# A change to a kernel

A Trainium2 kernel in raw Bass. Each change is traced through the code before it is run; then its result is given, and at the end why.

## The inputs

From the reference program:

~~~python
D_MODEL = 1024
BATCH = 1
SEQ = 256
DEPTH = 2
GRID_W = 64
CTX_LEN = 256
D_SSM = 512
SSM_GROUP = 16
N_SSM_GROUPS = D_SSM // SSM_GROUP
SSM_STATE = 64
D_CONV = 512
CONV_WIDTH = 31
CONV_PAD = CONV_WIDTH // 2
D_MIX = D_SSM + D_CONV
D_IN = D_SSM + 2 * D_CONV
D_FF = 2816
N_EXPERTS = 8
TOP_K = 2
D_FF_EXPERT = 2816
N_MOD = 6
EPS = 1e-6
DT_MIN = 1e-3
DT_MAX = 1e-1
kernel_name = "hybrid_s5_conformer_moe_dit"
~~~

The reference program's inputs, by name, type and shape:

~~~text
x: float32 [1, 256, 1024]
c: float32 [1, 1024]
ctx: float32 [1, 256, 1024]
c_ctx: float32 [1024]
w_ada: float32 [2, 1024, 6144]
b_ada: float32 [2, 6144]
g_pre_mix: float32 [2, 1024]
g_post_mix: float32 [2, 1024]
g_pre_ffn: float32 [2, 1024]
g_post_ffn: float32 [2, 1024]
w_in: float32 [2, 1024, 1536]
ssm_lam_re: float32 [2, 2, 32, 64]
ssm_lam_im: float32 [2, 2, 32, 64]
ssm_log_dt: float32 [2, 2, 32]
ssm_b_re: float32 [2, 2, 32, 64, 16]
ssm_b_im: float32 [2, 2, 32, 64, 16]
ssm_c_re: float32 [2, 2, 32, 16, 64]
ssm_c_im: float32 [2, 2, 32, 16, 64]
ssm_d: float32 [2, 512]
ssm_w_glu: float32 [2, 512, 512]
ssm_b_glu: float32 [2, 512]
conv_w: float32 [2, 31, 512]
conv_b: float32 [2, 512]
conv_ln_g: float32 [2, 512]
conv_ln_b: float32 [2, 512]
w_out: float32 [2, 1024, 1024]
ffn_w_gate: float32 [1, 1024, 2816]
ffn_w_up: float32 [1, 1024, 2816]
ffn_w_down: float32 [1, 2816, 1024]
moe_w_router: float32 [1, 1024, 8]
moe_b_router: float32 [1, 8]
moe_w_gate: float32 [1, 8, 1024, 2816]
moe_w_up: float32 [1, 8, 1024, 2816]
moe_w_down: float32 [1, 8, 2816, 1024]
~~~

## The kernel

This version passes the check below. Parts that the changes do not touch are left out, as marked.

~~~python
from contextlib import ExitStack
import concourse.bass as bass
from concourse import mybir
ALU = mybir.AluOpType
ACT = mybir.ActivationFunctionType
AX_X = mybir.AxisListType.X
F32 = mybir.dt.float32
I32 = mybir.dt.int32
U32 = mybir.dt.uint32
P = 128
HP = 64
TWO_PI = 6.283185307179586
# ... lines 13 to 18 left out
def hybrid_backbone(nc, x, c, ctx_in, c_ctx, w_ada, b_ada, g_pre_mix, g_post_mix, g_pre_ffn, g_post_ffn, w_in,
# ... lines 20 to 22 left out
    _, S, D = x.shape
    T = 2 * S
    L = w_ada.shape[0]
    KC = D // P
# ... lines 27 to 42 left out
    LAT = slice(S, T)
    ALL = slice(0, T)
    assert (S, D, L, DS, G, NS, GH, FN) == (256, 1024, 2, 512, 32, 64, 16, 22) and FE == FF
    with ExitStack() as stack:
        sems = {}
        def sem(name):
            if name not in sems:
                sems[name] = stack.enter_context(nc.semaphore(name))
            return sems[name]
        def sb(name, shape, dt=F32):
            return stack.enter_context(nc.sbuf_tensor(name, shape, dt))
        hT = sb("hT", [P, KC, T])
        aT = sb("aT", [P, KC, T])
# ... lines 56 to 60 left out
        ps = stack.enter_context(nc.psum_tensor("ps", [P, 8, 512], F32))
# ... lines 62 to 80 left out
        yE = view(0, [KC, T], "k t")
# ... lines 82 to 115 left out
        ones = sb("ones", [P, P])
        before = sb("before", [P, P])
        eyeh = sb("eyeh", [P, GH])
        eps_t = sb("eps_t", [P, 1])
# ... lines 120 to 138 left out
        sq = sb("sq", [P, 2, T])
        std = sb("std", [P, T])
        rstd = sb("rstd", [P, T])
# ... lines 142 to 144 left out
        gpre = std[:, 256:512].rearrange("p (d r q b) -> p d r q b", d=2, r=2, q=HQ)
        tS = sg[:, 0, :].rearrange("p (i d r x) -> p i d r x", i=2, d=2, r=2)
        dg = sb("dg", [P, 4, P])
        wr = sb("wr", [P, KC, NE])
        br = sb("br", [1, NE])
        lg = sb("lg", [P, 2, NE])
        top = sb("top", [P, 2, 8])
        topi = sb("topi", [P, 2, 8], U32)
        topf = sb("topf", [P, 2, 8])
        hot = sb("hot", [P, 2, 2, NE])
        gw = sb("gw", [P, 2, 4])
        gate = sb("gate", [P, 2, NE])
        mask = sb("mask", [P, 2, NE])
        key = sb("key", [P, NE])
        above = dg[:, 0, 0:NE * NE].rearrange("p (a e) -> p a e", a=NE)
        rank = sb("rank", [P, NE])
        cap = sb("cap", [P, NE])
        slot0 = sb("slot0", [P, NE])
        rel = sb("rel", [P, 2, NE])
        late = sb("late", [P, 2, NE])
        slot_of = sb("slot_of", [P, 2, NE])
        hotslot = dg[:, 1, 0:4 * NE].rearrange("p (i j e) -> p i j e", i=2, j=2)
        mine = sb("mine", [P, 2, 2])
        who = sb("who", [P, NE])
        who_i = sb("who_i", [P, NE], I32)
        most = sb("most", [P, 1])
        most_i = sb("most_i", [P, 1], I32)
        ssq = sb("ssq", [P, 2])
# ... lines 173 to 178 stand in the diff
        def table(h, qq, d):
            if qq == 0:
                return Fq[:, d]
            if h:
                v = work[:, 13824:14848] if d == 0 else aT[:, 2:4, :].rearrange("p k t -> p (k t)")
                return v.rearrange("p (r q x) -> p r q x", r=2, q=4)
            return F1[:, d]
        def quarter(l, h, qq):
            return 4 * l + 2 * h + (1 - qq if h else qq)
        ORDER = [0, PAD]
        for k in range(2, CW, 2):
            ORDER += [k] + ([k - 1 if k <= PAD else k + 1] if k < CW - 1 else [])
        assert sorted(ORDER) == list(range(CW))
        def exchanged(l, m):
            return aT[:, MC + m, LAT if l else ALL].rearrange("p (i t) -> p i t", t=S)
        xin = aT[:, :, :].rearrange("p k t -> p (k t)").rearrange("p (i n) -> p i n", i=4)
        def slot(n):
            return ring[:, (n % 3) * SLOT:(n % 3 + 1) * SLOT]
        def cols(w, a, b, at=0):
            return at, w.shape[0] // P, b - a, w[:, a:b].rearrange("(k p) n -> p k n", p=P)
        FU = FN // 2
        FH = KC // 2
        Sums = view(0, [2, 4, FH, P], "j s k m")
        Tsum = view(15872, [3, FH, 2, P], "n k i t")
        by_half = lambda v: v.rearrange("p (i h t) -> p i h t", i=2, h=2)
        B_of = aT[:].rearrange("p k (i h t) -> p k i h t", i=2, h=2)
        def T_of(n):
            return B_of[:, 0:FH, :, 1, :] if n == 3 else Tsum[:, {1: 0, 2: 1, 4: 2}[n]]
# ... lines 207 to 209 left out
        def carried(b, n):
            return sq[:, b % 2, 256 * n:256 * n + 256].rearrange("p (i t) -> p i t", i=2)
# ... lines 212 to 227 left out
        for l in range(L):
# ... lines 229 to 237 left out
            steps += [[cols(w_glu[l], 0, DS)]]
            used += [(f"glu_done{l}", MC)]
            at["out", l] = len(steps)
            steps += [[cols(w_out[l], 512 * i, 512 * i + 512)] for i in range(2)]
            used += [(f"y_done{4 * l + 1}", 4 * i + 4) for i in range(2)]
            if l == 0:
                add_unit(*UNITS[3])
                for i in range(FU):
                    at["ffn", i] = len(steps)
                    steps.append([cols(w, FF // 2 * h + P * i, FF // 2 * h + P * i + P, 2048 * j + 1024 * h)
                                  for j, w in enumerate((ffn_gate[0], ffn_up[0])) for h in range(2)])
                    used.append(("ffn_p", 14 * i + 14))
                at["down"] = len(steps)
                steps += [[cols(ffn_down[0], P * i, P * i + P)] for i in range(KC)]
                used += [("y_done3", i + 1) for i in range(KC)]
                add_unit(*UNITS[4])
        grouped = {at["glu", l]: w_glu[l] for l in range(L)}
        grouped.update({at["out", l] + i: w_out[l][:, 512 * i:512 * i + 512] for l in range(L) for i in range(2)})
        landed = []
        per_slot = [0, 0, 0]
        for n, s in enumerate(steps):
            per_slot[n % 3] += 16 * (len(s) if n not in grouped else MC + (grouped[n].shape[0] > DS))
            landed.append(per_slot[n % 3])
        def by_group(w, axis):
            if axis == 0:
                return w.rearrange("(h q a c) n -> h a q c n", h=2, a=2, c=GH)
            return w.rearrange("p (h q a c) -> p h a q c", h=2, a=2, c=GH)
        def weights(n, i=0):
            a, k, w, _ = steps[n][i]
            return slot(n)[:, a:a + k * w].rearrange("p (k w) -> p k w", k=k)
        def sorted_glu(l):
            return slot(at["glu", l])[:, MC * DS:2 * MC * DS].rearrange("p (k w) -> p k w", k=MC)
        def norm_cols(n):
            return LAT if n > 4 else ALL
        def streams(cs):
            return [(1, LAT)] if cs == LAT else [(0, slice(0, S)), (1, LAT)]
        flat_pad = apad[:].rearrange("p m i t -> p (m i t)")[:, 0:2 * D]
        ftok = flat_pad.rearrange("p (i n) -> p i n", i=2)
        CHUNK = [(0, 1024), (1024, 1024), (2048, 768)]
        NC = len(CHUNK)
        items = [(r, c) for p in range(NH) for c in range(NC) for r in (p, NH + p)]
        NI = len(items)
        def big(i):
            return items[i][0] < NH
        def heavy(i):
            return items[i][0] < NW
        def width(i):
            return CHUNK[items[i][1]][1]
        def parts(i):
            return 2 if big(i) else 1
        def piece(i, j):
            w = width(i)
            if heavy(i):
                return min(4, w // P - 4 * j), 512 * j, P, 4 * j
            if j:
                return 2, w // 2, TP * (w // 256), 4
            return w // 256, 0, P, 0
        def hidden(i):
            w = width(i)
            if heavy(i):
                return [(slice(0, P), 0, 0, w)]
            if not big(i):
                return [(slice(0, P), 0, 0, w // 2)]
            if w == 1024:
# ... lines 302 to 318 left out
        def wblock(n):
            n %= NBUF
            b = ring[:, 2048 * n:2048 * n + 2048] if n < 8 else \
                aT[:].rearrange("p k t -> p (k t)")[:, 2048 * (n - 8):2048 * (n - 8) + 2048]
# ... lines 323 to 432 left out
        def _(pool):
# ... lines 434 to 440 left out
            pool.memset(ones[:], 1.0).then_inc(n, 1)
            pool.memset(eps_t[:], EPS).then_inc(n, 1)
# ... lines 443 to 453 left out
            pool.affine_select(out=before[:], in_=ones[:], compare_op=ALU.is_gt, fill=0.0, base=0,
# ... lines 455 to 467 left out
        def _(act):
# ... lines 469 to 515 left out
                for k in range(k0, k1):
                    i = (l * MC + m) * CW + k
                    if i >= 8:
                        act.wait_ge(sem("tap_used"), i - 7)
                    act.activation(dgs[:, i % 8, :], eye2, ACT.Copy, scale=cwT[:, m, l * CW + ORDER[k]:l * CW + ORDER[k] + 1])\
                        .then_inc(sem("tap"), 1)
            def exchange(l, m):
                act.wait_ge(sem(f"gated{l}"), MC)
                for a in range(2):
                    to, fr = slice(HP * (1 - a), HP * (1 - a) + HP), slice(HP * a, HP * a + HP)
                    act.activation(exchanged(l, m)[to], apad[fr, m, l:2, PAD:PAD + S], ACT.Copy).then_inc(sem("exchanged"), 1)
            def sort_glu(l, k):
                n = at["glu", l]
                act.wait_ge(sem(f"ring_in{n % 3}"), landed[n])
                dst = sorted_glu(l)[:, k, :].rearrange("p (h a q c) -> p h a q c", h=2, a=2, c=GH)
                for h in range(2):
                    last = act.activation(dst[:, h], by_group(weights(n)[:, k, :], 1)[:, h], ACT.Copy)
                last.then_inc(sem("glu_sorted"), 1)
            def last_taps(l):
                for k in range(MC):
                    taps(l, 3, CW - MC + k, CW - MC + k + 1)
                    sort_glu(l, k)
            def vg_sig(l, m):
                act.wait_ge(sem(f"vg_done{l}"), m + 1)
                g = ps[:, 4 + m, S:T] if l else ps[:, 5 + 2 * (m % 2), :]
                act.activation(apad[:, m, l:2, PAD:PAD + S], g.rearrange("p (i t) -> p i t", t=S), ACT.Sigmoid)\
                    .then_inc(sem("vg_sig"), 1)
            def norm(n, src, ready):
                cs = norm_cols(n)
                for k in range(KC):
                    i = KC * n + k
                    ready(k)
                    if i >= 2:
# ... lines 549 to 554 stand in the diff
                act.activation(std[:, cs], ps[:, 6, cs], ACT.Sqrt, bias=eps_t[:, 0:1]).then_inc(sem("std_ready"), 1)
            def shift(n):
                l, i = n // 4, 3 * (n % 4 // 2)
                for k in range(KC):
                    for j, (s, cols_) in enumerate(streams(norm_cols(n))):
                        act.wait_ge(sem(f"scaled{n}"), k * len(streams(norm_cols(n))) + j + 1)
                        act.activation(aT[:, k, cols_], aT[:, k, cols_], ACT.Identity,
                                       bias=modT[:, l, KC * i + k, s:s + 1]).then_inc(sem(f"a_ready{n}"), 1)
            def conv_out(l, m):
                act.wait_ge(sem("tap_used"), (l * MC + m + 1) * CW)
                n = T - S * l
                act.activation(aT[:, MC + m, S * l:T], ps[:, 7, 0:n], ACT.Identity,
                               bias=vT[:, 72 + MC * l + m:73 + MC * l + m])
                act.activation(apad[:, m, l:2, PAD:PAD + S], ps[:, 6, 0:n].rearrange("p (i t) -> p i t", t=S), ACT.Copy)\
                    .then_inc(sem(f"conv_copied{l}"), 1)
            root(0)
            for l in range(L):
                lat = LAT if l else ALL
                n0 = 4 * l
                if l:
                    norm(n0, lambda k: hT[:, k, norm_cols(n0)], lambda k: act.wait_ge(sem("h_ready3"), k + 1))
                shift(n0)
                def copy_t1(i):
                    act.wait_ge(sem(f"u_done{l}"), i + 1)
                    act.activation(T1[:, :, i, :], ps[:, i, :].rearrange("p (g h) -> p g h", h=GH), ACT.Copy).then_inc(sem("t1_copied"), 1)
                def copy_x(h):
                    for i in range(4):
                        act.wait_ge(sem("x_done"), 4 * (2 * l + h) + i + 1)
# ... lines 583 to 598 left out
                def gelu(h):
                    act.wait_ge(sem("z_turned"), 2 * l + h + 1)
                    for a in range(2):
                        act.activation(aT[:, 2 * h + a, :].rearrange("p (b i t) -> p i b t", i=NB, t=CL),
# ... lines 603 to 650 left out
                taps(l, 1, 8, 24)
                copy_r(1, 1, R_BANKS)
                taps(l, 1, 24, CW)
                taps(l, 2, 0, 8)
                conv_out(l, 1)
                taps(l, 2, 8, CW)
                taps(l, 3, 0, 8)
                conv_out(l, 2)
                taps(l, 3, 8, CW - MC)
                last_taps(l)
                conv_out(l, 3)
                copy_yt(1)
                gelu(1)
                for m in range(MC):
                    act.wait_ge(sem("centred"), MC * l + m + 1)
                    if m >= 2:
                        act.wait_ge(sem("ln_used"), MC * l + m - 1)
                    act.activation(sq[:, m % 2, lat], aT[:, MC + m, lat], ACT.Square, scale=DS ** -0.5).then_inc(sem("ln_sq"), 1)
                act.wait_ge(sem("ln_used"), MC * l + MC)
                act.activation(std[:, lat], ps[:, 6, lat], ACT.Sqrt, bias=eps_t[:, 0:1]).then_inc(sem("ln_std"), 1)
                for m in range(MC):
                    act.wait_ge(sem(f"glu_done{l}"), m + 1)
                    if m >= 2:
                        act.wait_ge(sem("glu_used"), MC * l + m - 1)
                    act.activation(sg[:, m % 2, lat], ps[:, m, lat], ACT.Sigmoid,
                                   bias=vT[:, 64 + MC * l + m:65 + MC * l + m]).then_inc(sem("glu_sig"), 1)
                for m in range(MC):
                    act.wait_ge(sem("ln_scaled"), MC * l + m + 1)
# ... lines 679 to 685 stand in the diff
                    for b in range(2 * FU):
                        if b >= 2:
                            act.wait_ge(sem("ffn_c"), 7 * b - 7)
                        for i, n in enumerate((1, 5)):
                            act.wait_ge(sem("ffn_p"), made(b, n))
                            act.activation(carried(b, i), product(n), ACT.Copy).then_inc(sem("ffn_t"), 1)
                        if b % 2 == 0:
# ... lines 693 to 699 stand in the diff
                    .then_inc(sem("ftok_copied"), 1)
            act.wait_ge(sem("top2"), 1)
            act.activation(gw[:, :, 1:2], gw[:, :, 0:1], ACT.Exp).then_inc(sem("gate_exp"), 1)
            for i in range(4):
                act.wait_ge(sem("htok_turned"), i + 1)
                act.activation(htok[:, i // 2, 512 * (i % 2):512 * (i % 2) + 512], ps[:, i, :], ACT.Copy)\
                    .then_inc(sem("htok_copied"), 1)
            act.wait_ge(sem("gain_rows"), 1)
            act.activation(arow.rearrange("p (b n) -> p b n", b=2), ps[:, 6:8, :], ACT.Copy).then_inc(sem("arow_copied"), 1)
            def experts(ph):
                b0, t0, i0, p0 = ph * n_blocks, ph * n_parts, ph * NI, ph * NH
                for k in range(KC):
                    act.wait_ge(sem("gathered"), KC * ph + k + 1)
                    b = 2 * (k % 4)
                    act.activation(xg[:, k, :], ps[:, b:b + 2, :].rearrange("p b n -> p (b n)")[:, 0:NSLOTS], ACT.Copy)\
                        .then_inc(sem("moved"), 1)
                for i in range(4):
                    act.wait_ge(sem("gates_turned"), 5 * ph + i + 1)
                    act.activation(Gt[:, 4 * (i // 2):4 * (i // 2) + 4, P * (i % 2):P * (i % 2) + P],
                                   ps[:, i, :].rearrange("p (r s) -> p r s", r=4), ACT.Copy).then_inc(sem("moved"), 1)
                act.wait_ge(sem("gates_turned"), 5 * ph + 5)
                act.activation(Gt[:, NE:NE + NW, :].rearrange("p r (t s) -> p t r s", t=2),
                               ps[:, 4, :].rearrange("p (t r s) -> p t r s", t=2, r=NW), ACT.Copy).then_inc(sem("moved"), 1)
                def copy_turned(i):
                    for j in range(parts(i)):
                        act.wait_ge(sem("h_turned"), t0 + turned[i] - parts(i) + j + 1)
                        if i >= 2:
                            act.wait_ge(sem("block_used"), b0 + down_end[i - 2])
# ... lines 728 to 760 left out
            act.activation(who[:, 0:1], eps_t[:], ACT.Sqrt)
# ... lines 762 to 766 left out
            act.activation(rms[:], ssq[:], ACT.Sqrt, bias=eps_t[:, 0:1]).then_inc(sem("rms_ready"), 1)
        @block.tensor
        def _(pe):
            def mm(o, lhs, rhs, start=True, stop=True):
                return pe.matmul(o, lhs, rhs, start=start, stop=stop)
# ... lines 772 to 799 left out
                if l:
                    pe.wait_ge(sem("std_ready"), 3)
                for i in range(2):
                    for j in range(4):
                        last = turn(ps[:, 6 + i, P * j:P * j + P], Craw[:, i, j, :])
                    last.then_inc(sem("c_turned"), 1)
            def turn_in(l, h, qq, banks):
                n = quarter(l, h, qq)
                pe.wait_ge(sem("f_ready"), n + 1)
                if n:
                    pe.wait_ge(sem("w_copied"), 4 * n)
                for i in range(4):
                    if banks[i] in banks[0:i]:
                        pe.wait_ge(sem("w_copied"), 4 * n + 1 + banks.index(banks[i]))
                    for q in range(4):
                        last = turn(ps[:, banks[i], P * q:P * q + P], table(h, qq, i // 2)[:, i % 2, q, :])
                    last.then_inc(sem("w_turned"), 1)
            def respond(l, h, qq, banks):
                n = 4 * l + 2 * h + qq
                if n:
                    pe.wait_ge(sem("r_copied"), 4 * n)
                pe.wait_ge(sem("b_spread"), 16 * l + 16 if h else 4 * (n + 1))
                pe.wait_ge(sem("out_table"), 2 * (2 * l + h) + qq + 1)
                for d in range(2):
                    for q in range(4):
                        for r in range(2):
                            for a in range(2):
                                rows = slice(HP * a, HP * a + HP)
# ... lines 828 to 836 stand in the diff
            pe.wait_ge(sem("par"), 9)
            def modulation(n, b, bank):
                if n is None:
                    pe.wait_ge(sem("early_in"), 16)
                    w = early
                else:
                    step_in(n)
                    w = weights(n)
                w = w.rearrange("p k (m j r) -> p k j m r", j=4, r=32)
                for i in range(2):
                    for j in range(4):
                        last = mm(ps[32 * j:32 * j + 32, bank, :], sc[:, 2 * b + i, :], w[:, i, j],
                                  b == 0 and i == 0, b == BLOCKS - 1 and i == 1)
                last.then_inc(sem("ada_done"), 1)
            pe.wait_ge(sem("x_copied"), KC)
            modulation(at["ada", 0, 0, 0], 0, 7)
            norm(0)
            for b in range(1, BLOCKS):
                modulation(at["ada", 0, 0, b] if b < BLOCKS - 1 else None, b, 7)
            pe.wait_ge(sem("mod"), 1)
            placed = {(0, 0): {9: (0, 1, 0), 12: (0, 1, 1), 20: (0, 1, 2), 30: (0, 1, 3)},
                      (0, 1): {20: (0, 2, 0), 30: (0, 2, 1)}, (0, 2): {20: (0, 2, 2), 30: (0, 2, 3)},
                      (1, 0): {20: (1, 2, 0), 30: (1, 2, 1)}, (1, 1): {12: (1, 2, 2), 30: (1, 2, 3)}}
            def conv(l, m, k0=0, k1=CW):
                if k0 == 0:
                    pe.wait_ge(sem(f"gated{l}"), MC)
                    if m:
                        pe.wait_ge(sem(f"conv_copied{l}"), m)
                rows = [slice(HP * a, HP * a + HP) for a in range(2)]
                even, odd = [ps[:, b, 0:T - S * l].rearrange("p (i t) -> p i t", t=S) for b in (7, 6)]
                for s in range(k0, k1):
                    k, i = ORDER[s], (l * MC + m) * CW + s
                    pe.wait_ge(sem("tap"), i + 1)
                    if k % 2 == 0:
                        for a in range(2):
                            last = mm(even[rows[a]], dgs[rows[a], i % 8, :], apad[rows[a], m, l:2, k:k + S], k == 0, k == CW - 1)
                    else:
# ... lines 874 to 876 left out
                        for a in range(2):
                            last = mm(odd[rows[1 - a], :, lo:hi], dgs[rows[a], i % 8, :],
# ... lines 879 to 883 left out
            def strassen_in():
                def make(b, n, lhs, rhs):
                    if b == 0 and n >= 4:
                        pe.wait_ge(sem("ffn_tokens"), {5: 1, 6: 2, 7: 3, 4: 4}[n])
                    if b:
                        taken = {2: 1, 6: 2, 3: 3, 7: 5, 4: 7}
                        pe.wait_ge(*(sem("ffn_c"), 7 * b - 7 + taken[n]) if n in taken else
                                   (sem("ffn_t"), 2 * b - 2 + (1, 5).index(n) + 1))
                    for k in range(FH):
                        if b == 0 and n <= 2:
                            pe.wait_ge(sem("a_ready2"), 2 * (k if n == 1 else FH + k) + 2)
                        last = mm(product(n), lhs(k), rhs(k), k == 0, k == FH - 1)
                    last.then_inc(sem("ffn_p"), 1)
                for b in range(2 * FU):
                    i, j = b // 2, b % 2
                    if j == 0:
                        step_in(at["ffn", i])
                    a1, a2 = weights(at["ffn", i], 2 * j), weights(at["ffn", i], 2 * j + 1)
                    s1, s2, s3, s4 = [Sums[:, j, n] for n in range(4)]
                    make(b, 1, lambda k: a1[:, k, :], lambda k: B_of[:, k, :, 0, :])
                    pe.wait_ge(sem("ffn_s"), 4 * b + 1)
                    make(b, 5, lambda k: s1[:, k, :], lambda k: T_of(1)[:, k])
                    make(b, 2, lambda k: a1[:, FH + k, :], lambda k: B_of[:, FH + k, :, 0, :])
                    pe.wait_ge(sem("ffn_s"), 4 * b + 4)
                    make(b, 6, lambda k: s2[:, k, :], lambda k: T_of(2)[:, k])
                    make(b, 3, lambda k: s4[:, k, :], lambda k: B_of[:, FH + k, :, 1, :])
                    make(b, 7, lambda k: s3[:, k, :], lambda k: T_of(3)[:, k])
                    make(b, 4, lambda k: a2[:, FH + k, :], lambda k: T_of(4)[:, k])
            def project(n, w_at, width, rhs, ready, nk, cs, between=None):
                for m in range(KC):
                    if m * P % width == 0:
                        step_in(w_at + m * P // width)
                    if m >= 4:
                        pe.wait_ge(sem(f"y_copied{n}"), m - 3)
                    w = weights(w_at + m * P // width)
                    for k in range(nk):
                        if m == 0:
                            ready(k)
                        last = mm(ps[:, m % 4, cs], w[:, k, m * P % width:m * P % width + P], rhs(k), k == 0, k == nk - 1)
                    last.then_inc(sem(f"y_done{n}"), 1)
                    if between and m == 2:
                        between()
            for l in range(L):
                lat = LAT if l else ALL
                n0 = 4 * l
                if l:
                    norm(n0)
                    for b in range(2, BLOCKS):
                        modulation(at["ada", 1, 1, b], b, 7)
                n_in = at["in", l]
                def project_u(i):
                    w = weights(n_in)
                    for k in range(KC):
                        if i == 0:
                            pe.wait_ge(sem(f"a_ready{n0}"), 2 * k + 2)
                        last = mm(ps[:, i, :], aT[:, k, i:T:4], w[:, k, :], k == 0, k == KC - 1)
                    last.then_inc(sem(f"u_done{l}"), 1)
                def turn_u(i):
                    if i < 4:
                        pe.wait_ge(sem("t1_copied"), 4 * l + 4)
                    else:
                        pe.wait_ge(sem(f"u_copied{l}"), i - 3)
                    for g in range(4):
                        last = turn(ps[0:HP, i % 4, P * g:P * g + P], T1[:, 4 * i + g].rearrange("p i h -> p (i h)"))
                    last.then_inc(sem("u_turned"), 1)
                def project_vg(m, parts=(0, 1)):
                    for i in parts:
# ... lines 951 to 955 left out
                        for k in range(KC):
                            last = mm(o, w[:, k, P * m:P * m + P], aT[:, k, lat], k == 0, k == KC - 1)
                    if 1 in parts:
                        last.then_inc(sem(f"vg_done{l}"), 1)
                def states(h):
                    pe.wait_ge(sem(f"u_copied{l}"), 8)
                    pe.wait_ge(sem("w_copied"), 8 * (2 * l + h + 1))
                    for i in range(4):
                        for q in range(HQ):
                            for a in range(2):
                                last = mm(ps[HP * a:HP * a + HP, i, NJ * q:NJ * q + NJ],
                                          Wst[:, i // 2, i % 2, q, HP * a:HP * a + HP], U[:, 2 * (HQ * h + q) + a, :])
                        last.then_inc(sem("x_done"), 1)
                def outputs(h):
# ... lines 970 to 973 left out
                    for b in range(2):
                        for qi in range(4):
# ... lines 976 to 978 left out
                            for a in range(2):
                                mm(o[a], U[:, 2 * (HQ * h + q) + a, :], K[:, b, a, qi, :], True, False)
                            for d in range(2):
                                lo = GH * (1 - d)
                                for r in range(2):
                                    for a in range(2):
                                        last = mm(o[a], Pst[rows[a], d, r, q, :], E[rows[a], d, r, q, lo:lo + P],
# ... lines 986 to 1046 left out
                    for i in range(4, 8):
                        turn_u(i)
                    pe.wait_ge(sem("w_copied"), 24)
                    respond(l, 0, 0, range(4, 8))
                    states(0)
                    pe.wait_ge(sem("r_copied"), 20)
                    project_vg(0)
                    pe.wait_ge(sem("x_states"), 12)
                    respond(l, 0, 1, range(0, 4))
                    for m in range(1, MC):
                        project_vg(m)
                second_half()
                pe.wait_ge(sem("conv_summed"), MC * (l + 1))
                for m in range(MC):
                    last = mm(ps[:, 7, lat], ones[:], aT[:, MC + m, lat], m == 0, m == MC - 1)
                last.then_inc(sem("ln_sum"), 1)
                turn_y(1)
                pe.wait_ge(sem(f"z_ready{l}"), MC)
                pe.wait_ge(sem("glu_sorted"), MC * (l + 1))
                w = sorted_glu(l)
                for m in range(MC):
                    for k in range(MC):
                        last = mm(ps[:, m, lat], w[:, k, P * m:P * m + P], aT[:, k, lat], k == 0, k == MC - 1)
                    last.then_inc(sem(f"glu_done{l}"), 1)
                    if m == 1:
                        for j in range(MC):
                            pe.wait_ge(sem("ln_sq"), MC * l + j + 1)
                            mm(ps[:, 6, lat], ones[:], sq[:, j % 2, lat], j == 0, j == MC - 1).then_inc(sem("ln_used"), 1)
# ... lines 1075 to 1081 stand in the diff
                norm(n0 + 2)
                if l == 0:
                    for b in range(2, BLOCKS):
                        modulation(at["ada", 1, 0, b], b, 7)
                    strassen_in()
                    def tables():
                        pe.wait_ge(sem("mod"), 4)
# ... lines 1089 to 1095 stand in the diff
            for tt in range(2):
                tok = slice(S + P * tt, S + P * tt + P)
                for k in range(KC):
                    if tt == 0:
                        pe.wait_ge(sem("a_ready6"), k + 1)
                    mm(ps[:, 4, NE * tt:NE * tt + NE], aT[:, k, tok], wr[:, k, :], k == 0, False)
                last = mm(ps[:, 4, NE * tt:NE * tt + NE], ones[0:1, :], br[:], False, True)
            last.then_inc(sem("logits"), 1)
            for i in range(4):
                for k in range(4):
                    last = turn(ps[:, i, P * k:P * k + P], aT[:, 4 * (i % 2) + k, S + P * (i // 2):S + P * (i // 2) + P])
                last.then_inc(sem("ftok_turned"), 1)
            pe.wait_ge(sem("gain_diag"), KC)
            pe.wait_ge(sem("std_ready"), 7)
            for k in range(KC):
                last = mm(ps[:, 6 + k // 4, P * (k % 4):P * (k % 4) + P], ones[:], dgA[:, k, :])
            last.then_inc(sem("gain_rows"), 1)
            pe.wait_ge(sem("masked"), 2)
            mm(ps[:, 5, 0:NE], before[:], mask[:, 0], True, True)
            mm(ps[:, 5, NE:2 * NE], before[:], mask[:, 1], True, False)
            mm(ps[:, 5, NE:2 * NE], ones[:], mask[:, 0], False, True)
            mm(ps[:, 5, 2 * NE:3 * NE], ones[:], mask[:, 0], True, False)
            mm(ps[:, 5, 2 * NE:3 * NE], ones[:], mask[:, 1], False, True).then_inc(sem("counted"), 1)
            for i in range(4):
                pe.wait_ge(sem("ftok_copied"), i + 1)
                for k in range(4):
                    last = turn(ps[:, i, P * k:P * k + P], hT[:, 4 * (i % 2) + k, S + P * (i // 2):S + P * (i // 2) + P])
                last.then_inc(sem("htok_turned"), 1)
            def experts(ph):
# ... lines 1125 to 1132 left out
                for k in range(KC):
# ... lines 1134 to 1136 left out
                    for lo, hi in ((0, 512), (512, NSLOTS)):
                        for tt in range(2):
                            last = mm(ps[:, b + lo // 512, 0:hi - lo], ftok[:, tt, P * k:P * k + P], Sel[:, tt, lo:hi], tt == 0, tt == 1)
# ... lines 1140 to 1161 left out
                def project_in(n, i, bank, between):
                    r, w = items[i][0], width(i)
                    for d in range(KC // 2):
                        pe.wait_ge(sem(f"block_in{n % NBUF}"), 16 * (n // NBUF + 1))
                        b = wblock(n)
                        for j in range(2):
                            k = 2 * d + j
                            if heavy(i):
                                lhs = xg[:, k, P * r:P * r + P]
                                mm(ps[:, bank, :], lhs, b[:, j, 0:512], k == 0, k == KC - 1)
                                last = mm(ps[:, bank + 1, 0:w - 512], lhs, b[:, j, 512:w], k == 0, k == KC - 1)
                            else:
                                lhs = xg[:, k, SLOT0[r]:SLOT0[r] + HP]
                                for g in range(2):
                                    last = mm(ps[HP * g:HP * g + HP, bank, 0:w // 2], lhs,
                                              b[:, j, w // 2 * g:w // 2 * g + w // 2], k == 0, k == KC - 1)
                                if big(i):
                                    lhs = xg[:, k, SLOT0[r] + HP:SLOT0[r + 1]]
                                    for g in range(w // 256):
                                        last = mm(ps[TP * g:TP * g + TP, bank + 1, 0:256], lhs,
# ... lines 1182 to 1186 left out
                def project_out(n, i):
# ... lines 1188 to 1191 left out
                    for d in range(w // 256):
                        pe.wait_ge(sem(f"block_in{n % NBUF}"), 16 * (n // NBUF + 1))
                        b = wblock(n)
                        for j in range(2):
# ... lines 1196 to 1198 left out
                            for g in range(2):
                                if heavy(i):
                                    last = mm(ps[:, 5 + g, :], hTs[:, i % 2, t, :], b[:, j, 512 * g:512 * g + 512], first, end)
                                else:
                                    last = mm(ps[HP * g:HP * g + HP, 5 if big(i) else 7, :], hTs[:, i % 2, u, HP * h:HP * h + HP],
                                              b[:, j, 512 * g:512 * g + 512], first, end)
                            if big(i) and not heavy(i):
                                for g in range(4):
                                    last = mm(ps[TP * g:TP * g + TP, 6, 0:256], hTs[:, i % 2, 4 + t % 2, TP * (t // 2):TP * (t // 2) + TP],
# ... lines 1208 to 1211 left out
                def spread(p, q, bank):
# ... lines 1213 to 1219 left out
                    if p < NW:
                        mm(o, Gt[:, p, tok], yH[:, 512 * g:512 * g + 512], True, False)
                        mm(o, Gt[half, NH + p, tok], yL[half, :], False, True).then_inc(sem("spread"), 1)
                        return
                    mm(o, Gt[half, p, tok], yH[half, 0:512], True, False)
                    mm(o, Gt[half, NE + p - NW, tok], yB[half, :], False, False)
                    mm(o, Gt[half, NH + p, tok], yL[half, :], False, True).then_inc(sem("spread"), 1)
# ... lines 1227 to 1256 left out
        def _(dve):
# ... lines 1258 to 1305 left out
            for k in range(KC):
                dve.wait_ge(sem("x_copied"), k + 1)
                if k >= 2:
                    dve.wait_ge(sem("sq_used"), k - 1)
                stt(sq[:, k % 2, :], hT[:, k, :], 1.0 / D, hT[:, k, :], ALU.mult, ALU.mult).then_inc(sem("sq_ready"), 1)
# ... lines 1311 to 1423 left out
            def out_table(l, h):
                n = 4 * (CL + 1) * GH
                t0 = 15872 if l else 8704
                t = [b.rearrange("p i t -> p (i t)")[:, 0:n] for b in (sg[:], sq[:])] if h else \
                    [work[:, t0:t0 + n], work[:, t0 + n:t0 + 2 * n]]
                done = 0
                for b in range(2):
# ... lines 1431 to 1444 left out
                    ts_(tick[:], eps_t[:], 0.0, None, ALU.mult).then_inc(sem("out_table"), 1)
            def in_table(l, h, qq):
                if h:
                    dve.wait_ge(sem(f"k_in{qq}"), 16 * 15 * (2 * l + 1))
                elif l:
# ... lines 1450 to 1452 left out
                for d in range(2):
# ... lines 1454 to 1461 left out
                    done = cmul(o, u, v, (std[:], rstd[:]))
                need(done)
                ts_(tick[:], eps_t[:], 0.0, None, ALU.mult).then_inc(sem("f_ready"), 1)
# ... lines 1465 to 1471 left out
                g0 = 2 * (HQ * h + 4 * qq)
                dd = dT[:, l, g0:g0 + 8].rearrange("p (q a h) -> p a q h", a=2, h=1).broadcast_to([P, 2, 4, GH])
                ey = eyeh[:].rearrange("p (a q h) -> p a q h", a=1, q=1).broadcast_to([P, 2, 4, GH])
                link(tt_(t, ey, dd, ALU.mult))
                tt_(diag, diag, t, ALU.add).then_inc(sem("r_ready"), 1)
            def norm(n):
                cs = norm_cols(n)
                dve.wait_ge(sem("std_ready"), n + 1)
                link(dve.reciprocal(rstd[:, cs], std[:, cs]))
            def scale(n):
                if n:
                    norm(n)
                for k in range(KC):
                    for s, cs in streams(norm_cols(n)):
                        stt(aT[:, k, cs], hT[:, k, cs], amp[:, n // 4, n % 4, k, s:s + 1], rstd[:, cs], ALU.mult, ALU.mult)\
                            .then_inc(sem(f"scaled{n}"), 1)
            def add_back(n, y):
                norm(n)
                ss = streams(norm_cols(n))
                for k in range(KC):
                    for s, cs in ss:
                        stt(y(k, cs), y(k, cs), amp[:, n // 4, n % 4, k, s:s + 1], rstd[:, cs], ALU.mult, ALU.mult)\
                            .then_inc(sem(f"y_scaled{n}"), 1)
                    if k:
                        dve.wait_ge(sem(f"y_scaled{n}"), len(ss) * k)
                        cs = norm_cols(n)
                        tt_(hT[:, k - 1, cs], hT[:, k - 1, cs], y(k - 1, cs), ALU.add).then_inc(sem(f"h_ready{n}"), 1)
                dve.wait_ge(sem(f"y_scaled{n}"), len(ss) * KC)
# ... lines 1500 to 1508 stand in the diff
                qs = slice(HQ * h, HQ * h + HQ)
                def coef(table, r):
                    v = table[:].rearrange("p r (l d q) -> p r l d q", l=L, d=2)[:, r, l, :, qs]
                    return v.rearrange("p d (q b) -> p d q b", b=1)
                kre = rowsT[:, 0:2 * NJ].rearrange("p (d q b) -> p d q b", d=2, b=NB)
                kim = rowsT[:, 2 * NJ:6 * NJ].rearrange("p (d r q b) -> p d r q b", d=2, r=2, b=NB)
                shape = [P, 2, HQ, NB]
                mark(dve.tensor_copy(kre, coef(a1, 0).broadcast_to(shape)))
                for r in range(2):
                    done = mark(dve.tensor_copy(kim[:, :, r], coef(a1s, r).broadcast_to(shape)))
                kre = kre.rearrange("p d (r q) b -> p d r (q b)", r=1).broadcast_to([P, 2, 2, NJ])
                kim = kim.rearrange("p d r q b -> p d r (q b)")
                at_step = lambda s: X[:, :, :, s].rearrange("p d r q b -> p d r (q b)")
                t = [tS[:, i] for i in range(2)]
                dve.wait_ge(sem("x_states"), 4 * (2 * l + h) + 4)
                for s in range(1, NB):
                    need(done)
                    a = mark(tt_(t[0], at_step(s - 1), kre, ALU.mult))
                    b = mark(tt_(t[1], at_step(s - 1)[:, :, ::-1], kim, ALU.mult))
                    need(a)
                    done = mark(tt_(at_step(s), at_step(s), t[0], ALU.add))
                    need(done)
                    done = mark(tt_(at_step(s), at_step(s), t[1], ALU.add))
                    if within and s == 5:
                        within()
                need(done)
                perm = gcar.rearrange("p b d r q -> p d r q b")
                ends = X[:, :, :, NB - 1]
# ... lines 1537 to 1558 left out
                prods = [v.rearrange("p (q i b) -> p q i b", q=HQ, b=NB) for v in (sq[:, 0], sq[:, 1], sg[:, 1], rstd[:])]
# ... lines 1560 to 1577 left out
                ts_(tick[:], eps_t[:], 0.0, None, ALU.mult).then_inc(sem("p_ready"), 1)
            for l in range(L):
                lat = LAT if l else ALL
                n0 = 4 * l
                if l == 0:
                    norm(0)
                    modulate(0, 0, 7, rowsT)
                scale(n0)
                dve.wait_ge(sem(f"scaled{n0}"), KC * 2)
# ... lines 1587 to 1629 left out
                link(ts_(rstd[:, lat], ps[:, 7, lat], 1.0 / DS, None, ALU.mult))
                for m in range(MC):
                    tt_(aT[:, MC + m, lat], aT[:, MC + m, lat], rstd[:, lat], ALU.subtract).then_inc(sem("centred"), 1)
                dve.wait_ge(sem("ln_std"), l + 1)
                dve.wait_ge(sem("centred"), MC * l + MC)
                link(dve.reciprocal(rstd[:, lat], std[:, lat]))
                for m in range(MC):
                    tt_(aT[:, MC + m, lat], aT[:, MC + m, lat], rstd[:, lat], ALU.mult).then_inc(sem("ln_scaled"), 1)
                for m in range(MC):
                    dve.wait_ge(sem("glu_sig"), MC * l + m + 1)
                    tt_(GO[:, m, lat], aT[:, m, lat], sg[:, m % 2, lat], ALU.mult).then_inc(sem("glu_used"), 1)
                dve.wait_ge(sem("glu_used"), MC * l + MC)
                ts_(tick[:], eps_t[:], 0.0, None, ALU.mult).then_inc(sem("go_ready"), 1)
                copy_y(n0 + 1, lambda k, cs: yE[:, k, cs])
                add_back(n0 + 1, lambda k, cs: yE[:, k, cs])
                dve.wait_ge(sem(f"h_ready{n0 + 1}"), KC)
                scale(n0 + 2)
                if l == 0:
# ... lines 1648 to 1711 left out
                    copy_y(3, lambda k, cs: aT[:, k, cs], tables)
                    add_back(3, lambda k, cs: aT[:, k, cs])
# ... lines 1714 to 1835 left out
            ts_(tick[:], eps_t[:], 0.0, None, ALU.mult).then_inc(sem("summed"), 1)
# ... lines 1837 to 1870 left out
~~~

## The check

Each version is built for the chip and then run in the instruction-level simulator with its race detector on. The run must end, and the outputs must be finite and agree with the reference within bounds. A version can fail by a data race, a semaphore race, a deadlock, NaN or inf, wrong values, a read of memory that it has not written, or a refusal by the build. The simulator fills memory that was never written with NaN and refuses most reads of bytes that still belong to an earlier tile.

## Change 1, to the kernel above

~~~diff
--- before.py
+++ after.py
@@ -173,6 +173,7 @@
         rms = sb("rms", [P, 2])
         rrms = sb("rrms", [P, 2])
         tick = sb("tick", [P, 1])
+        root_tick = sb("root_tick", [P, 1])
         rowsT = spare[:, 3200:3712]
         eye2 = spare[:, 3712:3776]
         dgs = dg[:].rearrange("p a (b x) -> p (a b) x", b=2)
@@ -549,6 +550,14 @@
                         act.wait_ge(sem("sq_used"), i - 1)
                     act.activation(sq[:, i % 2, cs], src(k), ACT.Square, scale=D ** -0.5).then_inc(sem("sq_ready"), 1)
                 root(n)
+            def norm_projected(n, y):
+                def ready(k):
+                    if k < KC - 1:
+                        act.wait_ge(sem(f"y_copied{n}"), k + 1)
+                    else:
+                        act.activation(root_tick[:], eps_t[:], ACT.Sqrt)
+                        act.wait_ge(sem(f"y_done{n}"), KC)
+                norm(n, lambda k: y(k) if k < KC - 1 else ps[:, k % 4, norm_cols(n)], ready)
             def root(n):
                 cs = norm_cols(n)
                 act.wait_ge(sem("sq_used"), KC * n + KC)
@@ -679,7 +688,7 @@
                     act.activation(aT[:, MC + m, lat], aT[:, MC + m, lat], ACT.Silu,
                                    scale=vT[:, 80 + MC * l + m:81 + MC * l + m],
                                    bias=vT[:, 88 + MC * l + m:89 + MC * l + m]).then_inc(sem("cv_ready"), 1)
-                norm(n0 + 1, lambda k: yE[:, k, lat], lambda k: act.wait_ge(sem(f"y_copied{n0 + 1}"), k + 1))
+                norm_projected(n0 + 1, lambda k: yE[:, k, lat])
                 norm(n0 + 2, lambda k: hT[:, k, lat], lambda k: act.wait_ge(sem(f"h_ready{n0 + 1}"), k + 1))
                 shift(n0 + 2)
                 if l == 0:
@@ -693,7 +702,7 @@
                             for i, n in enumerate((4, 7)):
                                 act.wait_ge(sem("ffn_c"), 7 * b + n)
                                 act.activation(sg[:, i, :], sg[:, i, :], ACT.Silu).then_inc(sem("ffn_silu"), 1)
-                    norm(3, lambda k: aT[:, k, :], lambda k: act.wait_ge(sem("y_copied3"), k + 1))
+                    norm_projected(3, lambda k: aT[:, k, :])
             for i in range(4):
                 act.wait_ge(sem("ftok_turned"), i + 1)
                 act.activation(ftok[:, i // 2, 512 * (i % 2):512 * (i % 2) + 512], ps[:, i, :], ACT.Copy)\
@@ -828,9 +837,15 @@
                                 last = mm(ps[:, banks[2 * d + a], P * q:P * q + P], table(h, qq, d)[rows, r, q, :],
                                           E[rows, d, r, 4 * qq + q, GH * d:GH * d + P], start=r == 0, stop=r == 1)
                     last.then_inc(sem("r_done"), 2)
-            def norm(n, ks=range(KC)):
+            def norm_summed(n):
                 cs = norm_cols(n)
-                for k in ks:
+                pe.wait_ge(sem("sq_used"), KC * n + KC - 1)
+                mm(ps[:, 6, cs], ones[:], rstd[:, cs], True, False)
+                pe.wait_ge(sem("sq_ready"), KC * n + KC)
+                mm(ps[:, 6, cs], ones[:], sq[:, (KC - 1) % 2, cs], False, True).then_inc(sem("sq_used"), 1)
+            def norm(n):
+                cs = norm_cols(n)
+                for k in range(KC):
                     pe.wait_ge(sem("sq_ready"), KC * n + k + 1)
                     mm(ps[:, 6, cs], ones[:], sq[:, (KC * n + k) % 2, cs], k == 0, k == KC - 1).then_inc(sem("sq_used"), 1)
             pe.wait_ge(sem("silu_c"), 1)
@@ -1075,7 +1090,7 @@
                 pe.wait_ge(sem("go_ready"), l + 1)
                 project(n0 + 1, at["out", l], 512, lambda k: GO[:, k, lat] if k < MC else aT[:, k, lat],
                         lambda k: pe.wait_ge(sem("cv_ready"), MC * l + k - MC + 1) if k >= MC else None, KC, lat)
-                norm(n0 + 1)
+                norm_summed(n0 + 1)
                 if l == 0:
                     for b in range(2):
                         modulation(at["ada", 1, 0, b], b, 7)
@@ -1089,7 +1104,7 @@
                         turn_c(1)
                     pe.wait_ge(sem("hid_ready"), FN)
                     project(3, at["down"], P, lambda k: hid[:, k, :], lambda k: None, FN, ALL, tables)
-                    norm(3)
+                    norm_summed(3)
                     for b in range(2):
                         modulation(at["ada", 1, 1, b], b, 7)
             pe.wait_ge(sem("router_in"), 32)
@@ -1500,9 +1515,19 @@
                 cs = norm_cols(n)
                 tt_(hT[:, KC - 1, cs], hT[:, KC - 1, cs], y(KC - 1, cs), ALU.add).then_inc(sem(f"h_ready{n}"), 1)
             def copy_y(n, y, between=None):
+                cs = norm_cols(n)
                 for m in range(KC):
                     dve.wait_ge(sem(f"y_done{n}"), m + 1)
-                    dve.tensor_copy(y(m, norm_cols(n)), ps[:, m % 4, norm_cols(n)]).then_inc(sem(f"y_copied{n}"), 1)
+                    if m == KC - 1:
+                        dve.wait_ge(sem("sq_ready"), KC * n + KC)
+                    dve.tensor_copy(y(m, cs), ps[:, m % 4, cs]).then_inc(sem(f"y_copied{n}"), 1)
+                    if m == 1:
+                        dve.wait_ge(sem("sq_ready"), KC * n + 2)
+                        tt_(rstd[:, cs], sq[:, 0, cs], sq[:, 1, cs], ALU.add).then_inc(sem("sq_used"), 2)
+                    elif 1 < m < KC - 1:
+                        dve.wait_ge(sem("sq_ready"), KC * n + m + 1)
+                        dve.wait_ge(sem("sq_used"), KC * n + m)
+                        tt_(rstd[:, cs], rstd[:, cs], sq[:, m % 2, cs], ALU.add).then_inc(sem("sq_used"), 1)
                     if between:
                         between(m)
             def recur(l, h, within=None, after=None):
~~~

### Trace

1. Hunks in order.
   - `root_tick` adds an SBUF tile [P, 1].
   - ACT gains `norm_projected(n, y)`. It waits on `y_copied{n}` for k = 0..6 and on `y_done{n}` for k = 7, and reads `ps[:, 3, cs]` for k = 7.
   - The ACT calls for n0+1 and 3 switch to it.
   - PE gains `norm_summed` (reads `rstd` and `sq[:, 1]`, writes bank 6) and `norm` loses `ks`.
   - The PE calls for n0+1 and 3 switch.
   - DVE `copy_y` sums squares into `rstd`, increments `sq_used`, and waits on `sq_ready` before the last copy.

2. Does the new `sq_used` arithmetic agree with ACT? Take n = 1, base 8.
   - k = 0 has i = 8 and waits `sq_used` >= 7; k = 1 waits >= 8. Both are met by norm 0.
   - DVE at m = 1 waits `sq_ready` >= 10, adds `sq[:, 0]` and `sq[:, 1]`, and increments by 2 to 10.
   - k = 2 waits >= 9 and k = 3 waits >= 10; both overwrite squares already added.
   - DVE at m = 2 waits `sq_ready` >= 11 and `sq_used` >= 10, then increments to 11. m = 6 takes it to 15.
   - k = 7 (i = 15) waits >= 14, the m = 5 increment, and that add consumed `sq[:, 1]` of k = 5.
   - PE waits 15, then `sq_ready` >= 16, and increments to 16. `root(1)` waits 16.
   
   Eight increments per norm remain, so later bases are unchanged. An increment of 2 on a compute instruction already occurs in `last.then_inc(sem("r_done"), 2)`.

3. Can increments from two engines meet the same `sq_used` wait? The DVE's first increment follows `sq_ready` >= 8n+2. The ACT square for k = 1 posts that only after `sq_used` >= 8n, so all of the preceding norm's PE increments have arrived. Each later DVE increment waits for the previous count. PE posts its one increment after `sq_used` >= 8n+7. The next norm's PE increments follow on the same queue. The values therefore form a single chain, and that is what settles the semaphore race question.

4. Is there a cycle? DVE at m = 1 needs two squares, which need `y_copied` 1 and 2, and those copies are issued before the wait. DVE at m needs square m, whose `y_copied` m+1 was just posted and whose `sq_used` need of 8n+m-1 was met at m-1. At m = 7 DVE waits `sq_ready` 8n+8. ACT's k = 7 waits only `y_done` 8 and 8n+6. PE's m = 7 waits `y_copied` >= 4. PE reaches `norm_summed` only after the projection, and nothing in the copy loop waits on it. For n = 3, PE's `between` at m = 2 holds `mod` and `turn_c(1)`. The DVE-side `tables` is left out, but ACT already waited on `y_copied3` in order before the change. The new DVE waits are met by ACT's norm, which starts right after the ffn loop. No cycle appears.

5. PSUM access. For k = 7, ACT reads bank 7 % 4 = 3 after `y_done` 8. DVE's copy of the same bank waits for that square through `sq_ready` 8n+8. DVE's earlier bank 3 copy (m = 3) preceded PE's rewrite by `y_copied` >= 4. During ACT's read, DVE may copy bank 2 and PE may write bank 6; the Trainium skill's PSUM page forbids only two engines in the same bank and quadrant. Bank 6 for n = 3 held `turn_c` output earlier. The first matmul now waits for DVE's m = 6 add, later than the old `sq_ready` 25.

6. Values. Scale `D ** -0.5` squared gives x²/D. `rstd` holds squares 0 through 6, and `ones` sums it with start=True; the second matmul adds `sq[:, 1]` (k = 7 is odd) with stop=True. That is the old eight-term sum in another order. For n = 5, `cs` is LAT on all three engines and the PSUM columns match `project`'s `cs`. Square from PSUM by ACT is legal, and its input is the same number that the copy moves.

7. Is `rstd` free while it holds the sum? The m = 1 add writes every column before any read. Before n = 1 and n = 5 its last printed readers are the DVE's `ln_scaled` multiplies, which a `glu_used` wait follows on the same queue. PE reads it after `sq_used` 8n+7. DVE's reciprocal overwrites it after `std_ready` n+1, which follows `sq_used` 8n+8 on PE's second matmul; the skill's TensorE page says matmuls complete in program order, so the first is finished too.

8. For n = 3, `between(m)` runs DVE `tables` between the adds, and `in_table` uses `(std[:], rstd[:])` as scratch. Does `tables` call it? Those lines are left out. Printed hints point away: PE's `tables` only turns C, which feeds the output table; `out_table` with h = 0 takes its temporaries from `work`; and after `scale(n0)` DVE waits for every `scaled{n0}`, as a reuse of `rstd` would require. No printed line shows a collision. The same unseen body bears on `std`: `root(3)` can now run beside `between(6)`.

9. A removed wait: ACT formerly waited `y_copied` 8, so `std_ready` implied that the last copy had landed. Now the m = 7 copy of y(7) and the `stt` in `add_back` that reads y(7) are both on DVE, with no wait on that copy's own increment. Between them stands `link(dve.reciprocal(...))`, a later DVE instruction whose completion is evidently waited for before the `stt` that uses it. Before the `stt` for k = 7, DVE has also waited on `y_scaled` for 6 chunks. The skill says VectorE is strict FIFO, and a stale tail is possible only without a semaphore or an intervening op. Both stand here, so y(7) has landed.

10. `root_tick` reads `eps_t`, already read by `root(0)`, and nobody reads its output. Its growth is one small tile. `tt_` with two SBUF inputs starts at partition 0 in both. The in-place add at m = 2..6 waits on the previous add by `sq_used`.

11. Forecast: the version should pass. The riskiest new access is `rstd` as accumulator; its cross-engine reads are closed by `pe.wait_ge(sem("sq_used"), KC * n + KC - 1)`. What remains open is the unseen DVE `tables`, which would give wrong values or a race on `std`. Next comes how strictly the detector treats the y(7) copy on one queue.

Verdict before the run: it passes the check (chance of passing: 73 in 100).

### Result

The version passed the check. It also gave the right result on a Trainium2 chip.

## Why change 1 passed

A near version failed with a data race:

~~~text
PsumBankConflict: PSUM bank conflict (core 0): Activation READ(ps) and the earlier DVE READ(ps) both use PSUM bank 0, partitions 0-31, and nothing orders them: the earlier instruction is DVE instruction #503 and engine Activation is only synchronized with DVE instructions through #502.
Prior Instruction I-14340 : DVE TensorCopy wait:S[y_done1]>=1 out=[dt.float32@work_set:[[18944, 128], [1, 512]]] in=[dt.float32@ps_set:[[4096, 128], [1, 512]]]  update:S[y_copied1]++1
[cut]
~~~

From that version to this one (the hunks that bear on the fault; 3 others are left out):

~~~diff
--- before.py
+++ after.py
@@ -554,4 +551,12 @@
                     act.activation(sq[:, i % 2, cs], src(k), ACT.Square, scale=D ** -0.5).then_inc(sem("sq_ready"), 1)
                 root(n)
+            def norm_projected(n, y):
+                def ready(k):
+                    if k < KC - 1:
+                        act.wait_ge(sem(f"y_copied{n}"), k + 1)
+                    else:
+                        act.activation(root_tick[:], eps_t[:], ACT.Sqrt)
+                        act.wait_ge(sem(f"y_done{n}"), KC)
+                norm(n, lambda k: y(k) if k < KC - 1 else ps[:, k % 4, norm_cols(n)], ready)
             def root(n):
                 cs = norm_cols(n)
@@ -684,5 +689,5 @@
                                    scale=vT[:, 80 + MC * l + m:81 + MC * l + m],
                                    bias=vT[:, 88 + MC * l + m:89 + MC * l + m]).then_inc(sem("cv_ready"), 1)
-                norm(n0 + 1, lambda k: ps[:, k % 4, lat], lambda k: act.wait_ge(sem(f"y_done{n0 + 1}"), k + 1))
+                norm_projected(n0 + 1, lambda k: yE[:, k, lat])
                 norm(n0 + 2, lambda k: hT[:, k, lat], lambda k: act.wait_ge(sem(f"h_ready{n0 + 1}"), k + 1))
                 shift(n0 + 2)
@@ -698,5 +703,5 @@
                                 act.wait_ge(sem("ffn_c"), 7 * b + n)
                                 act.activation(sg[:, i, :], sg[:, i, :], ACT.Silu).then_inc(sem("ffn_silu"), 1)
-                    norm(3, lambda k: ps[:, k % 4, :], lambda k: act.wait_ge(sem("y_done3"), k + 1))
+                    norm_projected(3, lambda k: aT[:, k, :])
             for i in range(4):
                 act.wait_ge(sem("ftok_turned"), i + 1)
@@ -1515,4 +1519,6 @@
                 for m in range(KC):
                     dve.wait_ge(sem(f"y_done{n}"), m + 1)
+                    if m == KC - 1:
+                        dve.wait_ge(sem("sq_ready"), KC * n + KC)
                     dve.tensor_copy(y(m, cs), ps[:, m % 4, cs]).then_inc(sem(f"y_copied{n}"), 1)
                     if m == 1:
~~~

The easiest place to break is PSUM bank 3, where the last projected block is read twice. ACT squares it straight from `ps[:, k % 4, norm_cols(n)]` after `act.wait_ge(sem(f"y_done{n}"), KC)`, and DVE copies the same bank. Both would become ready on the same `y_done` count. What keeps them apart is `dve.wait_ge(sem("sq_ready"), KC * n + KC)` before the copy at m = 7: DVE reads only after ACT's square has completed. For k = 0 to 6 ACT reads the copied y in SBUF after `y_copied`, so no PSUM bank is shared there.

The near version let ACT read `ps[:, k % 4, lat]` for every k, with `y_done` as its ready wait and no `sq_ready` wait before the copy. Its message names that pair: the Activation read and the DVE TensorCopy that waits `S[y_done1]>=1`, both on bank 0, with nothing ordering them. That two engines may not touch one bank and quadrant together, two reads included, is stated by the message and by the Trainium skill's PSUM page, which measured read against read as a collision on trn2.

The running sum in `rstd` holds through the `sq_used` chain: 2 from the first add, five single increments, one from PE, eight per norm.

The trace in hindsight. The forecast was right. Step 5 decided it, with the `sq_ready` wait that orders the bank 3 reads; steps 2 to 4 close the counts and the cycle. Recounted for n = 1: 8, then 10, 11 to 15, then 16; the sums agree.

One sentence of step 5 is false: DVE cannot be copying bank 2 during ACT's read of bank 3, because ACT waited for `y_copied` 7, the m = 6 copy of bank 2, before its k = 6 square on the same queue. The verdict does not depend on it. Step 8 rested on left-out lines, the DVE `tables` body, and called them open; the passing run shows no collision there on `rstd` or `std` in the simulator. Step 9 rested on a guess about `link`, whose definition is not printed; the race detector accepted the y(7) copy followed by the scaling read. The correct run on a Trainium2 chip agrees with both.

To carry over. When a change makes a second engine read a PSUM bank directly, check that a semaphore orders it against the other engine's read of that bank, since two reads on one bank and quadrant already conflict.
